# A change to a kernel

A Trainium2 kernel in Tile. Each change is traced through the code before it is run; then its result is given, and at the end why.

## The inputs

From the reference program:

~~~python
D_MODEL = 1024
BATCH = 1
SEQ = 1024
DEPTH = 1
FOX_HEAD_DIM = 64
FOX_HEADS = (D_MODEL // 2) // FOX_HEAD_DIM
FOX_WIDTH = FOX_HEADS * FOX_HEAD_DIM
RET_HEAD_DIM = 128
RET_HEADS = (D_MODEL - FOX_WIDTH) // RET_HEAD_DIM
RET_WIDTH = RET_HEADS * RET_HEAD_DIM
MIX_WIDTH = FOX_WIDTH + RET_WIDTH
D_FF = 256 * int(math.ceil(8 * D_MODEL / 3 / 256))
CONV_WIDTH = 3
Q_BLOCK = 128
RET_CHUNK = 128
ROPE_BASE = 10000.0
LN_EPS = 1e-5
GN_EPS = 1e-6
ALPHA = (2 * DEPTH) ** 0.25
BETA = (8 * DEPTH) ** -0.25
IN_SIZES = [FOX_WIDTH, FOX_WIDTH, FOX_WIDTH, FOX_HEADS,
            RET_WIDTH, RET_WIDTH, RET_WIDTH, RET_WIDTH]
IN_COLS = sum(IN_SIZES)
IN_SPLITS = [int(v) for v in np.cumsum(IN_SIZES)[:-1]]
kernel_name = "fox_retnet_hymba_deepnorm_adaln_layer"
_drawn_inputs = setup_inputs
def setup_inputs(seed: int = 0) -> dict:
    key = jax.random.key(seed)
    ks = jax.random.split(key, 16)
    f32 = jnp.float32
    x = jax.random.normal(ks[0], (BATCH, SEQ, D_MODEL), f32)
    c = jax.random.normal(ks[1], (BATCH, D_MODEL), f32)
    w_ada = jax.random.normal(ks[2], (DEPTH, D_MODEL, 6 * D_MODEL), f32) * D_MODEL ** -0.5
    b_ada = 0.01 * jax.random.normal(ks[3], (DEPTH, 6 * D_MODEL), f32)
    col_scale = np.ones((IN_COLS,), np.float32)
    fv0 = 2 * FOX_WIDTH
    col_scale[fv0:fv0 + FOX_WIDTH] = BETA
    rv0 = 3 * FOX_WIDTH + FOX_HEADS + 2 * RET_WIDTH
    col_scale[rv0:rv0 + RET_WIDTH] = BETA
    w_in = (jax.random.normal(ks[4], (DEPTH, D_MODEL, IN_COLS), f32)
            * D_MODEL ** -0.5 * jnp.asarray(col_scale))
    b_f = 2.0 + 0.1 * jax.random.normal(ks[5], (DEPTH, FOX_HEADS), f32)
    w_out = jax.random.normal(ks[6], (DEPTH, MIX_WIDTH, D_MODEL), f32) * MIX_WIDTH ** -0.5 * BETA
    ln1_g = 1.0 + 0.02 * jax.random.normal(ks[7], (DEPTH, D_MODEL), f32)
    ln1_b = 0.02 * jax.random.normal(ks[8], (DEPTH, D_MODEL), f32)
    w_up = jax.random.normal(ks[9], (DEPTH, D_MODEL, 2 * D_FF), f32) * D_MODEL ** -0.5 * BETA
    conv_w = jax.random.normal(ks[10], (DEPTH, CONV_WIDTH, 2 * D_FF), f32) * CONV_WIDTH ** -0.5
    conv_b = 0.02 * jax.random.normal(ks[11], (DEPTH, 2 * D_FF), f32)
    w_down = jax.random.normal(ks[12], (DEPTH, D_FF, D_MODEL), f32) * D_FF ** -0.5 * BETA
    ln2_g = 1.0 + 0.02 * jax.random.normal(ks[13], (DEPTH, D_MODEL), f32)
    ln2_b = 0.02 * jax.random.normal(ks[14], (DEPTH, D_MODEL), f32)
    return {"x": x, "c": c, "w_ada": w_ada, "b_ada": b_ada, "w_in": w_in,
            "b_f": b_f, "w_out": w_out, "ln1_g": ln1_g, "ln1_b": ln1_b,
            "w_up": w_up, "conv_w": conv_w, "conv_b": conv_b, "w_down": w_down,
            "ln2_g": ln2_g, "ln2_b": ln2_b}
def setup_inputs(seed=0):
    import zlib
    import numpy as np
    out = dict(_drawn_inputs(seed))
    spreads = {}
    factors = {'b_ada': 8.0,
     'b_f': 64.0,
     'ln1_g': 7.872,
     'ln1_b': 8.283,
     'conv_b': 8.0,
     'ln2_g': 7.517,
     'ln2_b': 7.871}
    for name, (base, spread) in spreads.items():
        noise = np.random.default_rng([zlib.crc32(name.encode()), seed]).standard_normal(out[name].shape)
        drawn = base * np.exp(spread * noise) if base else spread * noise
        out[name] = __import__('jax').numpy.asarray(drawn.astype(out[name].dtype))
    for name, factor in factors.items():
        out[name] = (out[name] * factor).astype(out[name].dtype)
    return out
~~~

## The kernel

This version passes the check below.

~~~python
from contextlib import ExitStack
import concourse.bass as bass
import concourse.tile as tile
from concourse import mybir
from concourse.masks import make_identity
from concourse._compat import with_exitstack
F32 = mybir.dt.float32
F32R = mybir.dt.float32r
BF16 = mybir.dt.bfloat16
I32 = mybir.dt.int32
AF = mybir.ActivationFunctionType
ALU = mybir.AluOpType
P = 128
S = 1024
D = 1024
NT = S // P
ND = D // P
FH = 8
RH = 4
DFF = 2816
NFF = DFF // P
ALPHA = 2.0 ** 0.25
LN_EPS = 1e-5
GN_EPS = 1e-6
BIG = 1e30
@with_exitstack
def kernel_body(
    ctx: ExitStack,
    tc: tile.TileContext,
    x: bass.AP,
    xT: bass.AP,
    cT: bass.AP,
    ada1: bass.AP,
    ada2: bass.AP,
    b_cols: bass.AP,
    b_rows: bass.AP,
    w_ret: bass.AP,
    w_v: bass.AP,
    b_f: bass.AP,
    w_qk: bass.AP,
    w_out: bass.AP,
    ln1_cols: bass.AP,
    ln_rows: bass.AP,
    w_up: bass.AP,
    conv: bass.AP,
    w_down: bass.AP,
    trig: bass.AP,
    decay: bass.AP,
    rcols: bass.AP,
    out: bass.AP,
):
    nc = tc.nc
    PS = bass.MemoryType.PSUM
    cp = ctx.enter_context(tc.tile_pool(name="cp", bufs=1))
    sp = ctx.enter_context(tc.tile_pool(name="sp", bufs=1))
    dp = ctx.enter_context(tc.tile_pool(name="dp", bufs=1, space=bass.MemoryType.DRAM))
    NB = {"H": 16, "VM": 10, "R": 3, "X": 16, "S": 2, "T": 4}
    def slot(tag, shape, dtype, name):
        return sp.tile(shape, dtype, tag=tag, bufs=NB[tag], name=name)
    def tmp(shape, dtype, name):
        return sp.tile(shape, dtype, tag="T", bufs=4, name=name)
    def small(shape, name):
        return sp.tile(shape, F32, tag="s", bufs=24, name=name)
    def f(ap):
        return ap.bitcast(F32)
    ident = cp.tile([P, P], F32, tag="ident", name="ident")
    make_identity(nc, ident)
    identb = cp.tile([P, P], BF16, tag="identb", name="identb")
    nc.vector.tensor_copy(identb, ident)
    ones = cp.tile([P, P], F32, tag="ones", name="ones")
    nc.vector.memset(ones, 1.0)
    maskb = cp.tile([P, P], BF16, tag="maskb", name="maskb")
    nc.gpsimd.memset(maskb, 0.0)
    nc.gpsimd.affine_select(
        out=maskb, in_=maskb, pattern=[[-1, P]], compare_op=ALU.is_ge,
        fill=BIG, base=0, channel_multiplier=1,
    )
    tri = cp.tile([P, P], F32, tag="tri", name="tri")
    nc.gpsimd.memset(tri, 1.0)
    nc.gpsimd.affine_select(
        out=tri, in_=tri, pattern=[[1, P]], compare_op=ALU.is_ge,
        fill=0.0, base=0, channel_multiplier=-1,
    )
    cs = cp.tile([P, ND], F32, tag="cs", name="cs")
    nc.sync.dma_start(cs, cT)
    bcol = cp.tile([P, 4, ND], F32, tag="bcol", name="bcol")
    nc.sync.dma_start(bcol, b_cols)
    cse = small([P, ND], "cse")
    nc.scalar.activation(cse, cs, AF.Exp, scale=-1.0)
    nc.vector.tensor_scalar(out=cse, in0=cse, scalar1=1.0, scalar2=None, op0=ALU.add)
    nc.vector.reciprocal(cse, cse)
    nc.vector.tensor_tensor(out=cs, in0=cs, in1=cse, op=ALU.mult)
    for i in (0, 2):
        nc.vector.tensor_scalar(
            out=bcol[:, i, :], in0=bcol[:, i, :], scalar1=1.0, scalar2=None, op0=ALU.add
        )
    mod2 = cp.tile([P, 2, ND], F32, tag="mod2", name="mod2")
    g_row = cp.tile([P, D], F32, tag="g_row", name="g_row")
    def rsqrt(y, t, n, name):
        nc.vector.tensor_scalar(
            out=y.bitcast(I32), in0=t.bitcast(I32), scalar1=-0.5,
            scalar2=float(0x5F3759DF), op0=ALU.mult, op1=ALU.add,
        )
        w = small([P, n], f"w{name}")
        for _ in range(3):
            if n == 1:
                nc.vector.scalar_tensor_tensor(
                    out=w, in0=y, scalar=t, in1=y, op0=ALU.mult, op1=ALU.mult
                )
            else:
                nc.vector.tensor_tensor(out=w, in0=y, in1=y, op=ALU.mult)
                nc.vector.tensor_tensor(out=w, in0=w, in1=t, op=ALU.mult)
            nc.vector.tensor_scalar(
                out=w, in0=w, scalar1=-0.5, scalar2=1.5, op0=ALU.mult, op1=ALU.add
            )
            nc.vector.tensor_tensor(out=y, in0=y, in1=w, op=ALU.mult)
    ps = ctx.enter_context(tc.tile_pool(name="ps", bufs=1, space=PS))
    def bank2(name):
        return ps.tile([P, 1024], F32, tag="A", bufs=2, name=name)
    def bank(name):
        return ps.tile([P, 512], F32, tag="B", bufs=4, name=name)
    def bcast_rows(src, n):
        return bass.AP(tensor=src.tensor, offset=src.offset, ap=[[0, P], [1, n]])
    gates = dp.tile([2, D], F32, tag="gates", name="gates")
    def mod_part(m, k, st):
        if k == 0:
            st["acc"] = slot("VM", [P, D], F32, f"macc{m}")
        acc = st["acc"]
        a = st["a"]
        if k == 0:
            nc.vector.tensor_scalar(
                out=acc, in0=a, scalar1=cs[:, 0:1], scalar2=None, op0=ALU.mult
            )
        else:
            nc.vector.scalar_tensor_tensor(
                out=acc, in0=a, scalar=cs[:, k:k + 1], in1=acc,
                op0=ALU.mult, op1=ALU.add,
            )
    def mod_end(m, acc):
        if m < 2:
            pt = bank(f"mc{m}")
            for j in range(ND):
                nc.tensor.matmul(
                    pt[:, j:j + 1], acc[:, j * P:(j + 1) * P], ones[:, 0:1],
                    start=True, stop=True,
                )
            nc.vector.tensor_tensor(
                out=mod2[:, m, :], in0=pt[:, :ND], in1=bcol[:, 2 + m, :], op=ALU.add
            )
            return
        row = slot("R", [1, D], F32, f"grow{m}")
        nc.sync.dma_start(row, b_rows[m - 2:m - 1, :])
        for n in range(2):
            sl = slice(n * 512, (n + 1) * 512)
            pt = bank(f"mr{m}_{n}")
            nc.tensor.matmul(pt[0:1, :], ones[:, 0:1], acc[:, sl], start=True, stop=True)
            nc.vector.tensor_tensor(
                out=row[:, sl], in0=row[:, sl], in1=pt[0:1, :], op=ALU.add
            )
        nc.sync.dma_start(gates[m - 2:m - 1, :], row)
    hhi, hlo = [], []
    def ret_w(h, j, raw):
        tag = "X" if h % 2 == 0 else "VM"
        w = slot(tag, [P, 2, 512], F32R, f"wr{h}_{j}")
        nc.scalar.copy(w[:, 0, :], raw)
        nc.gpsimd.tensor_tensor(
            out=w[:, 1, :], in0=raw, in1=f(w[:, 0, :]), op=ALU.subtract
        )
        return w
    def three(pt, ahi, alo, whi, wlo, start, stop):
        nc.tensor.matmul(pt, ahi, whi, start=start, stop=False)
        nc.tensor.matmul(pt, ahi, wlo, start=False, stop=False)
        nc.tensor.matmul(pt, alo, whi, start=False, stop=stop)
    fa = [bank2(f"fa{i}") for i in range(2)]
    first = [fa[0][:, :512], fa[0][:, 512:], fa[1][:, :512], fa[1][:, 512:]]
    first += [bank(f"fb{i}") for i in range(3)]
    w0 = []
    mod1 = cp.tile([P, ND, 2], F32, tag="mod1", name="mod1")
    def h_slice(j):
        a = [slot("VM", [P, 4, 256], F32, f"ada1_{j}_{k}") for k in range(2)]
        for k in range(2):
            nc.sync.dma_start(a[k], ada1[j, :, 4 * k:4 * k + 4, :])
        xt = slot("X", [P, S], F32, f"xt{j}")
        nc.sync.dma_start(xt, xT[j * P:(j + 1) * P, :])
        raw = slot("R", [P, 512], F32, f"wrr0_{j}")
        nc.sync.dma_start(raw, w_ret[0, :, j, :])
        acc = tmp([P, 256], F32, f"acc1_{j}")
        for k in range(ND):
            src = a[k // 4][:, k % 4, :]
            if k == 0:
                nc.vector.tensor_scalar(
                    out=acc, in0=src, scalar1=cs[:, 0:1], scalar2=None, op0=ALU.mult
                )
            else:
                nc.vector.scalar_tensor_tensor(
                    out=acc, in0=src, scalar=cs[:, k:k + 1], in1=acc,
                    op0=ALU.mult, op1=ALU.add,
                )
        return acc, xt, raw
    def h_mod(j, acc, xt, raw):
        pt = bank(f"m1_{j}")
        for i in range(2):
            nc.tensor.matmul(
                pt[:, i:i + 1], acc[:, i * P:(i + 1) * P], ones[:, 0:1],
                start=True, stop=True,
            )
            nc.scalar.activation(
                mod1[:, j, i:i + 1], pt[:, i:i + 1], AF.Identity, bias=bcol[:, i, j:j + 1]
            )
        nc.scalar.activation(
            xt, xt, AF.Identity, scale=mod1[:, j, 0:1], bias=mod1[:, j, 1:2]
        )
        hi = slot("H", [P, S], F32R, f"hhi{j}")
        lo = slot("H", [P, S], F32R, f"hlo{j}")
        nc.scalar.copy(hi, xt)
        nc.gpsimd.tensor_tensor(out=lo, in0=xt, in1=f(hi), op=ALU.subtract)
        hhi.append(hi)
        hlo.append(lo)
        w0.append(ret_w(0, j, raw))
    hs = [h_slice(0), h_slice(1)]
    h_mod(0, *hs[0])
    for j in range(ND):
        if j + 2 < ND:
            hs.append(h_slice(j + 2))
        hi, lo = hhi[j], hlo[j]
        for c in range(7):
            if c == 3 and j + 1 < ND:
                h_mod(j + 1, *hs[j + 1])
            t = hi[:, c * P:(c + 1) * P]
            nc.tensor.matmul(first[c], t, w0[j][:, 0, :], start=(j == 0), stop=False)
            nc.tensor.matmul(first[c], t, w0[j][:, 1, :], start=False, stop=False)
        for c in range(7):
            nc.tensor.matmul(first[c], lo[:, c * P:(c + 1) * P], w0[j][:, 0, :],
                             start=False, stop=(j == ND - 1))
    tr = slot("S", [P, 2, NT, 64], F32, "trig")
    nc.sync.dma_start(tr, trig)
    dec = slot("S", [P, RH, P], F32, "dec")
    nc.sync.dma_start(dec, decay)
    rc = cp.tile([P, 3, RH], F32, tag="rc", name="rc")
    nc.sync.dma_start(rc, rcols)
    mixR = dp.tile([RH, P, S], F32, tag="mixR", name="mixR")
    def ret_load(h, j, ws):
        raw = slot("R", [P, 2, 512], F32, f"wrr{h}_{j}")
        nc.sync.dma_start(raw, w_ret[h, :, j:j + 2, :])
        ws.append(ret_w(h, j, raw[:, 0, :]))
        ws.append(ret_w(h, j + 1, raw[:, 1, :]))
    def ret_proj(h, c, ws, part, pt):
        if part == 0:
            pt = bank2(f"rp{h}_{c}")[:, :512]
        for j in range(4 * part, 4 * part + 4):
            three(pt, hhi[j][:, c * P:(c + 1) * P], hlo[j][:, c * P:(c + 1) * P],
                  ws[j][:, 0, :], ws[j][:, 1, :], j == 0, j == ND - 1)
        return pt
    def ret_evac(h, c, pt, st):
        row = st["st"][c // 2][:, c % 2, :]
        nc.scalar.copy(row, pt)
        qk = row[:, 0:256].rearrange("p (a b d) -> p a b d", a=2, b=2)
        cos = tr[:, 0, c, :]
        sb = tr[:, 1, c, :].unsqueeze(1).to_broadcast([P, 2, 64])
        t2 = tmp([P, 2, 2, 64], F32, f"rt{h}_{c}")
        nc.gpsimd.tensor_tensor(out=t2[:, :, 0, :], in0=qk[:, :, 1, :], in1=sb, op=ALU.mult)
        nc.gpsimd.tensor_tensor(out=t2[:, :, 1, :], in0=qk[:, :, 0, :], in1=sb, op=ALU.mult)
        nc.vector.tensor_tensor(
            out=qk, in0=qk, in1=cos.unsqueeze(1).unsqueeze(1).to_broadcast([P, 2, 2, 64]),
            op=ALU.mult,
        )
        nc.vector.tensor_tensor(
            out=qk[:, :, 0, :], in0=qk[:, :, 0, :], in1=t2[:, :, 0, :], op=ALU.subtract
        )
        nc.vector.tensor_tensor(
            out=qk[:, :, 1, :], in0=qk[:, :, 1, :], in1=t2[:, :, 1, :], op=ALU.add
        )
    def ret_a(h, c, st):
        row = st["st"][c // 2][:, c % 2, :]
        pq = bank(f"pq{h}_{c}")
        nc.tensor.transpose(pq[:, 0:128], row[:, 0:P], ident)
        nc.tensor.transpose(pq[:, 128:256], row[:, P:2 * P], ident)
        qkT = tmp([P, 256], F32, f"qkT{h}_{c}")
        nc.scalar.copy(qkT, pq[:, 0:256])
        st["qkT", c] = qkT
        if c < NT - 1:
            kz = sp.tile([P, P], F32, tag="kz", bufs=1, name=f"kz{h}_{c}")
            nc.vector.tensor_scalar(
                out=kz, in0=row[:, P:2 * P], scalar1=rc[:, 0, h:h + 1], scalar2=None,
                op0=ALU.mult,
            )
            st["kz"] = kz
    def ret_b(h, c, st):
        row = st["st"][c // 2][:, c % 2, :]
        qkT, v = st["qkT", c], row[:, 2 * P:3 * P]
        pS = bank(f"pS{h}_{c}")
        nc.tensor.matmul(pS[:, 0:128], qkT[:, 128:256], qkT[:, 0:128], start=True, stop=True)
        if c < NT - 1:
            nc.tensor.matmul(pS[:, 128:256], st["kz"], v, start=True, stop=True)
        sT = sp.tile([P, P], F32, tag="sT", bufs=1, name=f"sT{h}_{c}")
        nc.vector.tensor_tensor(out=sT, in0=pS[:, 0:128], in1=dec[:, h, :], op=ALU.mult)
        st["sT"] = sT
        if c < NT - 1:
            R = sp.tile([P, P], F32, tag="Rs", bufs=2, name=f"R{h}_{c}")
            if c == 0:
                nc.vector.tensor_copy(R, pS[:, 128:256])
            else:
                nc.vector.scalar_tensor_tensor(
                    out=R, in0=st["R"][-1], scalar=rc[:, 1, h:h + 1], in1=pS[:, 128:256],
                    op0=ALU.mult, op1=ALU.add,
                )
            st["R"].append(R)
    def ret_c(h, c, st):
        row = st["st"][c // 2][:, c % 2, :]
        q, k, v, g = (row[:, i * P:(i + 1) * P] for i in range(4))
        po = bank(f"po{h}_{c}")
        nc.tensor.matmul(po[:, 0:128], st["sT"], v, start=True, stop=(c == 0))
        if c > 0:
            nc.tensor.matmul(
                po[:, 0:128], st["qkT", c][:, 0:128], st["R"][c - 1], start=False, stop=True
            )
        bs = small([P, 6], f"bs{h}_{c}")
        nc.vector.bn_stats(out=bs, in_=po[:, 0:128])
        nc.scalar.copy(q, po[:, 0:128])
        nc.vector.bn_aggr(out=st["mv"][:, c, :], in_=bs)
        nc.scalar.activation(k, g, AF.Exp, scale=-1.0)
        nc.vector.tensor_scalar(out=k, in0=k, scalar1=1.0, scalar2=None, op0=ALU.add)
        nc.vector.reciprocal(k, k)
        nc.vector.tensor_tensor(out=g, in0=g, in1=k, op=ALU.mult)
    def ret_norm(h, st):
        t = small([P, NT], f"gt{h}")
        nc.vector.tensor_scalar(
            out=t, in0=st["mv"][:, :, 1], scalar1=rc[:, 2, h:h + 1], scalar2=None,
            op0=ALU.mult,
        )
        nc.vector.tensor_scalar(
            out=t, in0=t, scalar1=rc[:, 2, h:h + 1], scalar2=GN_EPS,
            op0=ALU.mult, op1=ALU.add,
        )
        r = small([P, NT], f"gr{h}")
        rsqrt(r, t, NT, f"g{h}")
        nc.vector.tensor_scalar(
            out=r, in0=r, scalar1=rc[:, 2, h:h + 1], scalar2=None, op0=ALU.mult
        )
        for c in range(NT):
            row = st["st"][c // 2][:, c % 2, :]
            o, g = row[:, 0:P], row[:, 3 * P:4 * P]
            nc.vector.tensor_scalar(
                out=o, in0=o, scalar1=st["mv"][:, c, 0:1], scalar2=r[:, c:c + 1],
                op0=ALU.subtract, op1=ALU.mult,
            )
            nc.gpsimd.tensor_tensor(out=o, in0=o, in1=g, op=ALU.mult)
    def ret_out(h, st):
        for half in range(2):
            pt = bank(f"py{h}_{half}")
            for i in range(4):
                c = half * 4 + i
                nc.tensor.transpose(
                    pt[:, i * P:(i + 1) * P], st["st"][c // 2][:, c % 2, 0:P], ident
                )
            for q in range(2):
                yt = tmp([P, 256], F32, f"yt{h}_{half}_{q}")
                nc.scalar.copy(yt, pt[:, q * 256:(q + 1) * 256])
                s0 = half * 512 + q * 256
                nc.sync.dma_start(mixR[h, :, s0:s0 + 256], yt)
    wv = []
    def v_load(j):
        raw = slot("R", [P, 2, 520], F32, f"wvr{j}")
        nc.sync.dma_start(raw, w_v[:, j:j + 2, :])
        for i in range(2):
            w = slot("X", [P, 2, 520], F32R, f"wv{j + i}")
            nc.scalar.copy(w[:, 0, :], raw[:, i, :])
            nc.gpsimd.tensor_tensor(
                out=w[:, 1, :], in0=raw[:, i, :], in1=f(w[:, 0, :]), op=ALU.subtract
            )
            wv.append(w)
    sts = []
    def ret_state(h):
        sts.append({
            "st": [slot("X", [P, 2, 512], F32, f"rst{h}_{i}") for i in range(4)],
            "mv": sp.tile([P, NT, 2], F32, tag="mv", bufs=2, name=f"mv{h}"),
            "R": [],
        })
    mst = {}
    items = []
    for n in range(RH * NT):
        items.append((n, ret_a, n))
        if n > 0:
            items.append((n, ret_c, n - 1))
            if n % NT == 0:
                items.append((n, ret_norm, n - 1))
            if n % NT == 2:
                items.append((n, ret_out, n - 3))
        items.append((n, ret_b, n))
    last = RH * NT - 1
    items += [(last, ret_c, last), (last, ret_norm, last), (last + 5, ret_out, last)]
    items = [t for t in items if t[2] >= 0]
    def emit(m, count):
        if items and m - items[0][0] >= 2:
            count += 2
        while count > 0 and items and items[0][0] <= m:
            _, fn, n = items.pop(0)
            h, c = divmod(n, NT)
            if fn in (ret_norm, ret_out):
                fn(h, sts[h])
            else:
                fn(h, c, sts[h])
                count -= 1
    def mod_load(n):
        m, k = divmod(n, ND)
        if m < 4:
            mst["next"] = slot("R", [P, D], F32, f"ada2_{m}_{k}")
            nc.sync.dma_start(mst["next"], ada2[m, k])
    def mod_piece(n):
        m, k = divmod(n, ND)
        if m < 4:
            mst["a"] = mst["next"]
            mod_load(n + 1)
            mod_part(m, k, mst)
            if k == ND - 1:
                mod_end(m, mst["acc"])
    ret_state(0)
    for c in range(7):
        ret_evac(0, c, first[c], sts[0])
    ws, nws = w0, []
    for j in range(0, ND, 2):
        ret_load(1, j, nws)
    mod_load(0)
    for m in range(NT - 1, RH * NT):
        h, c = divmod(m, NT)
        if c == 0:
            ret_state(h)
            ws, nws = nws, []
        pt = ret_proj(h, c, ws, 0, None)
        emit(m - 1, 2)
        ret_proj(h, c, ws, 1, pt)
        ret_evac(h, c, pt, sts[h])
        emit(m - 1, 1)
        if m >= NT:
            mod_piece(m - NT)
        if h > 0 and 3 <= c < 7:
            if h < RH - 1:
                ret_load(h + 1, 2 * (c - 3), nws)
            else:
                v_load(2 * (c - 3))
    def fox_w(h):
        raw = slot("R", [P, ND, P], F32, f"wqkr{h}")
        nc.sync.dma_start(raw, w_qk[h])
        whi = slot("X", [P, ND, P], F32R, f"wqh{h}")
        wlo = slot("X", [P, ND, P], F32R, f"wql{h}")
        nc.scalar.copy(whi, raw)
        nc.gpsimd.tensor_tensor(out=wlo, in0=raw, in1=f(whi), op=ALU.subtract)
        return whi, wlo
    bfb = cp.tile([P, FH], F32, tag="bfb", name="bfb")
    nc.sync.dma_start(bfb, bcast_rows(b_f, FH))
    L = cp.tile([P, NT, FH], F32, tag="L", name="L")
    V2 = [slot("VM", [P, NT, P], F32R, f"V2_{h}") for h in range(FH)]
    cum_d = dp.tile([64, P], F32, tag="cum_d", name="cum_d")
    def v_proj(c, n):
        n0, n1 = (0, 256) if n == 0 else (256, 520)
        pt = bank2(f"vp{c}_{n}") if c % 2 else bank(f"vp{c}_{n}")
        for j in range(ND):
            three(pt[:, :n1 - n0], hhi[j][:, c * P:(c + 1) * P],
                  hlo[j][:, c * P:(c + 1) * P],
                  wv[j][:, 0, n0:n1], wv[j][:, 1, n0:n1], j == 0, j == ND - 1)
        if n == 1:
            nc.vector.tensor_tensor(
                out=L[:, c, :], in0=pt[:, 256:264], in1=bfb, op=ALU.add
            )
        for i in range(4):
            h = 4 * n + i
            a, b = (0, 64) if h % 2 == 0 else (64, 0)
            nc.scalar.copy(V2[h][:, c, a:a + 64], pt[:, i * 64:(i + 1) * 64])
            nc.vector.tensor_tensor(
                out=V2[h][:, c, b:b + 64], in0=pt[:, i * 64:(i + 1) * 64],
                in1=f(V2[h][:, c, a:a + 64]), op=ALU.subtract,
            )
    def lt(name):
        return sp.tile([P, NT, FH], F32, tag="lt", bufs=4, name=name)
    def log_forget():
        e = lt("le")
        nc.scalar.activation(e, L, AF.Abs)
        nc.scalar.activation(e, e, AF.Exp, scale=-1.0)
        z = lt("lz")
        nc.vector.tensor_scalar(out=z, in0=e, scalar1=2.0, scalar2=None, op0=ALU.add)
        nc.vector.reciprocal(z, z)
        nc.vector.tensor_tensor(out=z, in0=z, in1=e, op=ALU.mult)
        z2 = lt("lz2")
        nc.vector.tensor_tensor(out=z2, in0=z, in1=z, op=ALU.mult)
        nc.vector.tensor_scalar(
            out=e, in0=z2, scalar1=1.0 / 17.0, scalar2=1.0 / 15.0, op0=ALU.mult, op1=ALU.add
        )
        for k in (13, 11, 9, 7, 5, 3, 1):
            nc.vector.tensor_tensor(out=e, in0=e, in1=z2, op=ALU.mult)
            nc.vector.tensor_scalar(
                out=e, in0=e, scalar1=1.0 / k, scalar2=None, op0=ALU.add
            )
        nc.vector.scalar_tensor_tensor(
            out=e, in0=e, scalar=2.0, in1=z, op0=ALU.mult, op1=ALU.mult
        )
        nc.vector.tensor_scalar(out=L, in0=L, scalar1=0.0, scalar2=None, op0=ALU.min)
        nc.vector.tensor_tensor(out=L, in0=L, in1=e, op=ALU.subtract)
        Lp = lt("lp")
        nc.vector.memset(Lp[:, 0, :], 0.0)
        for c in range(1, NT):
            nc.vector.tensor_tensor(
                out=Lp[:, c, :], in0=Lp[:, c - 1, :], in1=L[:, c - 1, :], op=ALU.add
            )
        return Lp
    def cum_forget(Lp):
        pc = bank("pcum")
        nc.tensor.matmul(pc[:, :64], tri, L.rearrange("p c h -> p (c h)"),
                         start=True, stop=False)
        nc.tensor.matmul(pc[:, :64], ones, Lp.rearrange("p c h -> p (c h)"),
                         start=False, stop=True)
        cum = lt("cum")
        cumr = cum.rearrange("p c h -> p (c h)").rearrange("p (h c) -> p h c", h=FH)
        nc.vector.tensor_copy(cumr, pc[:, :64].rearrange("p (c h) -> p h c", h=FH))
        return cum
    def cum_store(cum):
        pc = bank("pcumT")
        nc.tensor.transpose(pc[:64, :P], cum.rearrange("p c h -> p (c h)"), ident)
        cumT = tmp([64, P], F32, "cumT")
        nc.vector.tensor_copy(cumT, pc[:64, :P])
        nc.sync.dma_start(cum_d, cumT)
    for q in range(2 * NT):
        n, c = 1 - q // NT, q % NT
        v_proj(c, n)
        emit(RH * NT + q, 2)
        if q % 2 == 0:
            mod_piece(RH * NT - NT + q // 2)
        if q == 3:
            w = fox_w(0)
        if q == 9:
            Lp = log_forget()
        if q == 11:
            cum = cum_forget(Lp)
            nw = fox_w(1)
        if q == 12:
            cum_store(cum)
    mixF = {}
    def fox_alloc(h):
        t = {n: slot("X", [P, S], F32R, f"{n}{h}") for n in ("qh", "ql", "ks")}
        t["nb"] = slot("X", [P, S], F32, f"nb{h}")
        nc.sync.dma_start(t["nb"], bass.AP(
            tensor=cum_d.tensor, offset=cum_d.offset + h * S, ap=[[0, P], [1, S]]))
        return t
    def fox_proj(h, w, T, t, part):
        whi, wlo = w
        qh, ql, ks = T["qh"], T["ql"], T["ks"]
        sl = slice(t * 512, (t + 1) * 512)
        if part == 0:
            T["pt"] = bank(f"qk{h}_{t}")
        pt = T["pt"]
        for j in (2 * part, 2 * part + 1):
            nc.tensor.matmul(pt, whi[:, j, :], hhi[j][:, sl], start=(j == 0), stop=False)
            nc.tensor.matmul(pt, whi[:, j, :], hlo[j][:, sl], start=False, stop=False)
            nc.tensor.matmul(
                pt, wlo[:, j, :], hhi[j][:, sl], start=False, stop=(j == ND - 1)
            )
        if part == 3:
            nc.scalar.activation(qh[:64, sl], pt[:64], AF.Copy, scale=-0.125)
            nc.vector.scalar_tensor_tensor(
                out=ql[:64, sl], in0=pt[:64], scalar=-0.125, in1=f(qh[:64, sl]),
                op0=ALU.mult, op1=ALU.subtract,
            )
            nc.scalar.copy(ks[:64, sl], pt[64:])
            nc.vector.tensor_tensor(
                out=ks[64:, sl], in0=pt[64:], in1=f(ks[:64, sl]), op=ALU.subtract
            )
            nc.scalar.copy(qh[64:, sl], f(qh[:64, sl]))
            nc.vector.tensor_copy(ql[64:, sl], f(ql[:64, sl]))
    def fox_scores(h, i, T):
        qh, ql, ks, nb = T["qh"], T["ql"], T["ks"], T["nb"]
        span = (i + 1) * P
        if (h * NT + i) % 3 == 2 and h < FH - 1:
            Ssb = slot("R", [P, S], F32, f"S{h}_{i}")
        else:
            Ssb = slot("S", [P, S], F32, f"S{h}_{i}")
        cuts = [(0, min(max(span, 256), 512))]
        if span > 512:
            cuts.append((512, max(span, 768)))
        mn = small([P, 1], f"mn{h}_{i}")
        qs = slice(i * P, (i + 1) * P)
        pt = bank2(f"ps{h}_{i}")
        for k0, k1 in cuts:
            last = k0 <= i * P < k1
            nc.tensor.matmul(pt[:, k0:k1], qh[:, qs], ks[:, k0:k1], start=True, stop=False)
            nc.tensor.matmul(pt[:, k0:k1], ql[:, qs], ks[:, k0:k1],
                             start=False, stop=not last)
            if last:
                nc.tensor.matmul(pt[:, i * P:(i + 1) * P], identb, maskb,
                                 start=False, stop=True)
        nc.vector.tensor_tensor_reduce(
            out=Ssb[:, :span], in0=pt[:, :span], in1=nb[:, :span], scale=1.0, scalar=3e38,
            op0=ALU.add, op1=ALU.min, accum_out=mn,
        )
        den = small([P, 1], f"dn{h}_{i}")
        nc.scalar.activation(
            Ssb[:, :span], Ssb[:, :span], AF.Exp, scale=-1.0, bias=mn, accum_out=den,
        )
        nc.vector.reciprocal(den, den)
        nc.gpsimd.tensor_tensor(
            out=Ssb[:, :span], in0=Ssb[:, :span], in1=den.to_broadcast([P, span]),
            op=ALU.mult,
        )
        return Ssb
    PT = {}
    def fox_turn(h, i, Ssb):
        g, qo = divmod(i, 2)
        nkb = 2 * g + 2
        if qo == 0:
            PT[h, g] = [[slot("X", [P, 4, 256], F32R, f"pt{h}_{g}_{t}_{u}") for u in range(2)]
                        for t in range((nkb + 3) // 4)]
            for u in range(2):
                nc.gpsimd.memset(
                    f(PT[h, g][(nkb - 1) // 4][u][:, (nkb - 1) % 4, 0:128]), 0.0)
        for t in range((i + 4) // 4):
            kbs = range(4 * t, min(4 * t + 4, i + 1))
            n = len(kbs)
            pt = bank(f"pt{h}_{i}_{t}")
            for kb in kbs:
                nc.tensor.transpose(
                    pt[:, (kb % 4) * P:(kb % 4 + 1) * P], Ssb[:, kb * P:(kb + 1) * P], ident
                )
            src = pt[:, :n * P].rearrange("p (k q) -> p k q", q=P)
            dh = PT[h, g][t][0][:, :n, qo * P:(qo + 1) * P]
            dl = PT[h, g][t][1][:, :n, qo * P:(qo + 1) * P]
            nc.scalar.copy(dh, src)
            nc.vector.tensor_tensor(out=dl, in0=src, in1=f(dh), op=ALU.subtract)
    def fox_pv(h, g):
        odd = h % 2
        nkb = 2 * g + 2
        pts = PT.pop((h, g))
        pv = bank(f"pv{h}_{g}")
        for kb in range(nkb):
            for u in range(2):
                nc.tensor.matmul(
                    pv[:, :256], V2[h][:, kb, :], pts[kb // 4][u][:, kb % 4, :],
                    start=(kb == 0 and u == 0), stop=(kb == nkb - 1 and u == 1),
                )
        a, b = (0, 64) if not odd else (64, 0)
        dst = mixF[h // 4, g // 2][a:a + 64, (h // 2) % 2, (g % 2) * 256:(g % 2) * 256 + 256]
        nc.scalar.copy(dst, pv[b:b + 64, :256])
        nc.vector.tensor_tensor(out=dst, in0=pv[a:a + 64, :256], in1=dst, op=ALU.add)
    lnc = cp.tile([P, 2, ND], F32, tag="lnc", name="lnc")
    nc.sync.dma_start(lnc, ln1_cols)
    AB = cp.tile([P, 2, ND], F32, tag="AB", name="AB")
    nc.vector.tensor_tensor(out=AB, in0=lnc, in1=mod2[:, 0:1, :].to_broadcast([P, 2, ND]),
                            op=ALU.mult)
    nc.vector.tensor_tensor(out=AB[:, 1, :], in0=AB[:, 1, :], in1=mod2[:, 1, :], op=ALU.add)
    def ln_stats(acc, nm):
        bs = small([P, 2, 6], f"lbs{nm}")
        for n in range(2):
            nc.vector.bn_stats(out=bs[:, n, :], in_=acc[:, n * 512:(n + 1) * 512])
        mv = small([P, 2], f"lmv{nm}")
        nc.vector.bn_aggr(out=mv, in_=bs)
        t = small([P, 1], f"lt{nm}")
        nc.vector.tensor_scalar(out=t, in0=mv[:, 1:2], scalar1=LN_EPS, scalar2=None, op0=ALU.add)
        r = small([P, 1], f"lr{nm}")
        rsqrt(r, t, 1, f"l{nm}")
        return mv[:, 0:1], r
    def layer_norm_(acc, nm):
        mu, r = ln_stats(acc, nm)
        nb_ = small([P, 1], f"lnb{nm}")
        nc.vector.scalar_tensor_tensor(
            out=nb_, in0=mu, scalar=-1.0, in1=r, op0=ALU.mult, op1=ALU.mult
        )
        nc.scalar.activation(acc, acc, AF.Identity, scale=r, bias=nb_)
    accs = []
    h2 = {}
    lrow = {}
    def residual(i):
        if i % 4 == 0:
            for k in range(2):
                lrow[k] = slot("X" if i == 0 else "H", [P, D], F32, f"lrow{k}_{i}")
                nc.sync.dma_start(lrow[k], bcast_rows(ln_rows[k], D))
                nc.scalar.activation(lrow[k], lrow[k], AF.Copy, scale=ALPHA)
        nc.gpsimd.tensor_tensor(out=accs[i], in0=accs[i], in1=lrow[0], op=ALU.mult)
        nc.gpsimd.tensor_tensor(out=accs[i], in0=accs[i], in1=lrow[1], op=ALU.add)
    def h2_tiles(i):
        half, q0 = i // 4, (i % 4) * P
        acc = accs[i]
        if i % 4 == 0:
            for jp in range(4):
                for u in range(2):
                    h2[jp, half, u] = slot("X", [P, 2, 512], F32R, f"h2_{jp}_{half}_{u}")
        for q in range(2):
            pt = bank(f"nT{i}_{q}")
            for b in range(4):
                j = 4 * q + b
                nc.tensor.transpose(pt[:, b * P:(b + 1) * P], acc[:, j * P:(j + 1) * P], ident)
            for jp in range(2 * q, 2 * q + 2):
                t_ = tmp([P, 2, P], F32, f"hf{i}_{jp}")
                for b in range(2):
                    j = 2 * jp + b
                    nc.scalar.activation(
                        t_[:, b, :], pt[:, (j % 4) * P:(j % 4 + 1) * P], AF.Identity,
                        scale=AB[:, 0, j:j + 1], bias=AB[:, 1, j:j + 1],
                    )
                dh = h2[jp, half, 0][:, :, q0:q0 + P]
                nc.vector.tensor_copy(dh, t_)
                nc.vector.tensor_tensor(
                    out=h2[jp, half, 1][:, :, q0:q0 + P], in0=t_, in1=f(dh), op=ALU.subtract
                )
    wo, wraw = {}, {}
    WO = (4, 5, 6, 7, 0, 1, 2, 3)
    def wo_load(m):
        wraw[m] = slot("X", [P, D], F32, f"wor{m}")
        nc.sync.dma_start(wraw[m], w_out[m * P:(m + 1) * P, :])
    def wo_split(m):
        raw = wraw[m]
        hi = slot("H", [P, D], F32R, f"woh{m}")
        lo = slot("H", [P, D], F32R, f"wol{m}")
        nc.scalar.copy(hi, raw)
        eng = nc.gpsimd if m % 2 == 0 else nc.vector
        eng.tensor_tensor(out=lo, in0=raw, in1=f(hi), op=ALU.subtract)
        wo[m] = (hi, lo)
    sos, mxs, ops = {}, {}, {}
    def op_load(i):
        acc = slot("VM", [P, D], F32, f"acc{i}")
        nc.sync.dma_start(acc, x[i * P:(i + 1) * P, :])
        accs.append(acc)
        so = slot("S", [P, S], F32, f"so{i}")
        sos[i] = so
        nc.sync.dma_start(
            so[:, 0:512].rearrange("p (h s) -> p h s", h=RH),
            mixR[:, :, i * P:(i + 1) * P].rearrange("h d s -> d h s"),
        )
    def op_split(i, m4):
        half, q0 = i // 4, (i % 4) * P
        s_ = slot("R", [P, 2, 4, P], F32R, f"mxs{i}_{m4}")
        for k in range(2):
            if m4 == 0:
                src = mixF[k, half][:, :, q0:q0 + P]
            else:
                src = sos[i][:, 256 * k:256 * k + 256].rearrange("p (h s) -> p h s", h=2)
            nc.scalar.copy(s_[:, 0, 2 * k:2 * k + 2, :], src)
            nc.vector.tensor_tensor(
                out=s_[:, 1, 2 * k:2 * k + 2, :], in0=src,
                in1=f(s_[:, 0, 2 * k:2 * k + 2, :]), op=ALU.subtract,
            )
        mxs[i, m4] = s_
    def op_mm(i, m4):
        if m4 == 1:
            ops[i] = bank2(f"op{i}")
        s_ = mxs[i, m4]
        for n in range(2):
            sl = slice(n * 512, (n + 1) * 512)
            for m in range(4 * m4, 4 * m4 + 4):
                three(ops[i][:, sl], s_[:, 0, m % 4, :], s_[:, 1, m % 4, :],
                      wo[m][0][:, sl], wo[m][1][:, sl], m == 4, m == 3)
    def op_end(i):
        acc, t_ = accs[i], sos[i][:, 512:1024]
        for n in range(2):
            sl = slice(n * 512, (n + 1) * 512)
            nc.vector.tensor_tensor(out=t_, in0=ops[i][:, sl], in1=g_row[:, sl], op=ALU.mult)
            nc.vector.scalar_tensor_tensor(
                out=acc[:, sl], in0=acc[:, sl], scalar=ALPHA, in1=t_,
                op0=ALU.mult, op1=ALU.add,
            )
        layer_norm_(acc, f"a{i}")
    LAG = 2
    T = {0: fox_alloc(0)}
    for t in range(2):
        for part in range(4):
            fox_proj(0, w, T[0], t, part)
    Sb = {}
    for s_ in range(FH * NT + LAG + 1):
        h, i = divmod(s_, NT)
        if h < FH:
            if i == 0:
                if h % 4 == 0:
                    for half in range(2):
                        mixF[h // 4, half] = slot("VM", [P, 2, 512], F32, f"mixF{h // 4}_{half}")
                w = nw
                if h + 1 < FH:
                    T[h + 1] = fox_alloc(h + 1)
            Sb[s_] = fox_scores(h, i, T[h])
            if i == NT - 1 and h + 2 < FH:
                nw = fox_w(h + 2)
        r = s_ - LAG - 1
        if r >= 0 and r % 2 == 1:
            fox_pv(r // NT, (r % NT) // 2)
        r = s_ - LAG
        if 0 <= r < FH * NT:
            fox_turn(r // NT, r % NT, Sb.pop(r))
        if h + 1 < FH:
            fox_proj(h + 1, w, T[h + 1], i // 4, i % 4)
        elif h == FH - 1:
            if i == 0:
                for m in WO:
                    wo_load(m)
                nc.sync.dma_start(g_row, bcast_rows(gates[0], D))
            wo_split(WO[i])
            if i == 6:
                for q in range(2):
                    op_load(q)
                    op_split(q, 1)
        elif s_ == FH * NT:
            for q in range(2):
                op_mm(q, 1)
    for i in range(NT):
        op_split(i, 0)
        op_mm(i, 0)
        op_end(i)
        if i + 2 < NT:
            op_load(i + 2)
            op_split(i + 2, 1)
        if 1 <= i < NT - 1:
            op_mm(i + 1, 1)
        if i > 0:
            h2_tiles(i - 1)
            if i - 1 < 4:
                residual(i - 1)
    def up_w(m, tag="R"):
        raw = slot(tag, [P, ND, P], F32, f"wur{m}")
        nc.sync.dma_start(raw, w_up[m])
        hi = slot("H", [P, ND, P], F32R, f"wuh{m}")
        lo = slot("H", [P, ND, P], F32R, f"wul{m}")
        nc.scalar.copy(hi, raw)
        nc.vector.tensor_tensor(out=lo, in0=raw, in1=f(hi), op=ALU.subtract)
        return hi, lo
    cw = cp.tile([P, 2 * NFF, 4], F32, tag="cw", name="cw")
    nc.sync.dma_start(cw, conv)
    def up_half(m, w, pt, t):
        whi, wlo = w
        o = pt[:, t * 512:(t + 1) * 512]
        for j in range(ND):
            hh = h2[j // 2, t, 0][:, j % 2, :]
            hl = h2[j // 2, t, 1][:, j % 2, :]
            nc.tensor.matmul(o, whi[:, j, :], hh, start=(j == 0), stop=False)
            nc.tensor.matmul(o, whi[:, j, :], hl, start=False, stop=False)
            nc.tensor.matmul(o, wlo[:, j, :], hh, start=False, stop=(j == ND - 1))
    def conv3(m, pt):
        y = slot("VM" if m < NFF else "S", [P, S], F32, f"y{m}")
        nc.scalar.activation(y, pt, AF.Identity, scale=cw[:, m, 2:3], bias=cw[:, m, 3:4])
        nc.vector.scalar_tensor_tensor(
            out=y[:, 1:], in0=pt[:, :S - 1], scalar=cw[:, m, 1:2], in1=y[:, 1:],
            op0=ALU.mult, op1=ALU.add,
        )
        nc.vector.scalar_tensor_tensor(
            out=y[:, 2:], in0=pt[:, :S - 2], scalar=cw[:, m, 0:1], in1=y[:, 2:],
            op0=ALU.mult, op1=ALU.add,
        )
        return y
    def up(ff):
        ys = []
        for u in range(2):
            m = u * NFF + ff
            pt = bank2(f"up{m}")
            for t in range(2):
                up_half(m, uw[ff][u], pt, t)
            ys.append(conv3(m, pt))
        return ys
    def geglu(ff, ya, yb):
        nc.scalar.activation(ya, ya, AF.Gelu)
        nc.vector.tensor_tensor(out=ya, in0=ya, in1=yb, op=ALU.mult)
        gh = slot("H", [P, S], F32R, f"gh{ff}")
        gl = slot("H", [P, S], F32R, f"gl{ff}")
        nc.scalar.copy(gh, ya)
        nc.vector.tensor_tensor(out=gl, in0=ya, in1=f(gh), op=ALU.subtract)
        gs[ff] = (gh, gl)
    def down_w(ff):
        tag = "X" if ff >= NFF - 3 else "H"
        raw = slot("R", [P, D], F32, f"wdr{ff}")
        nc.sync.dma_start(raw, w_down[ff * P:(ff + 1) * P, :])
        nc.gpsimd.tensor_tensor(out=raw, in0=raw, in1=g_row, op=ALU.mult)
        hi = slot(tag, [P, D], F32R, f"wdh{ff}")
        lo = slot(tag, [P, D], F32R, f"wdl{ff}")
        nc.scalar.copy(hi, raw)
        nc.vector.tensor_tensor(out=lo, in0=raw, in1=f(hi), op=ALU.subtract)
        wd[ff] = (hi, lo)
    def down_tile(i, ffs, sums=None):
        for n in range(2):
            sl = slice(n * 512, (n + 1) * 512)
            pt = bank(f"dn{i}_{n}_{ffs[0]}")
            for q, ff in enumerate(ffs):
                gh, gl = gs[ff]
                three(pt, gh[:, i * P:(i + 1) * P], gl[:, i * P:(i + 1) * P],
                      wd[ff][0][:, sl], wd[ff][1][:, sl], q == 0, q == len(ffs) - 1)
            if sums is None:
                nc.vector.tensor_tensor(
                    out=accs[i][:, sl], in0=accs[i][:, sl], in1=pt, op=ALU.add
                )
            else:
                nc.vector.tensor_tensor_reduce(
                    out=accs[i][:, sl], in0=accs[i][:, sl], in1=pt, scale=1.0,
                    scalar=(0.0 if n == 0 else sums[:, 0:1]), op0=ALU.add, op1=ALU.add,
                    accum_out=sums[:, n:n + 1],
                )
    def finish1(i):
        nmu = small([P, 1], f"fm{i}")
        nc.vector.tensor_scalar(
            out=nmu, in0=fin[i][:, 1:2], scalar1=-1.0 / D, scalar2=None, op0=ALU.mult
        )
        sq = slot("S", [P, D], F32, f"fsq{i}")
        ss = small([P, 1], f"fs{i}")
        nc.scalar.activation(sq, accs[i], AF.Square, bias=nmu, accum_out=ss)
        nc.scalar.activation(ss, ss, AF.Sqrt, scale=1.0 / D, bias=epsc)
        fin[i] = (nmu, ss)
    def finish2(i):
        nmu, r = fin[i]
        nc.vector.reciprocal(r, r)
        nc.vector.tensor_tensor(out=nmu, in0=nmu, in1=r, op=ALU.mult)
        nc.scalar.activation(accs[i], accs[i], AF.Identity, scale=r, bias=nmu)
        eng = nc.gpsimd if i < NT - 1 else nc.vector
        eng.tensor_tensor(out=accs[i], in0=accs[i], in1=fr[0], op=ALU.mult)
    def finish3(i):
        nc.vector.tensor_tensor(out=accs[i], in0=accs[i], in1=fr[1], op=ALU.add)
        nc.sync.dma_start(out[i * P:(i + 1) * P, :], accs[i])
    gs, wd, fr = {}, {}, []
    uw = {0: (up_w(0), up_w(NFF, "S"))}
    p0 = [bank2(f"up{m}") for m in (0, NFF)]
    for u in range(2):
        up_half(u * NFF, uw[0][u], p0[u], 0)
    h2_tiles(NT - 1)
    nc.sync.dma_start(g_row, bcast_rows(gates[1], D))
    for u in range(2):
        up_half(u * NFF, uw[0][u], p0[u], 1)
    y0 = [conv3(u * NFF, p0[u]) for u in range(2)]
    def up_w2(ff):
        if ff < NFF:
            uw[ff] = (up_w(ff), up_w(NFF + ff))
    up_w2(1)
    geglu(0, *y0)
    for i in range(4, NT):
        residual(i)
    down_w(0)
    def up_step(ff):
        ys = up(ff)
        up_w2(ff + 1)
        geglu(ff, *ys)
    chunks = [[0]] + [[a, a + 1] for a in range(1, NFF - 3, 2)] + [[NFF - 3, NFF - 2, NFF - 1]]
    for ci, ffs in enumerate(chunks[:-1]):
        nxt = chunks[ci + 1]
        for ff in ffs[1:]:
            up_step(ff)
        up_step(nxt[0])
        if len(nxt) == 3:
            up_step(nxt[1])
            up_step(nxt[2])
        for i in range(NT):
            down_tile(i, ffs)
        for ff in nxt:
            down_w(ff)
    for k in range(2):
        r_ = slot("H", [P, D], F32, f"frow{k}")
        nc.sync.dma_start(r_, bcast_rows(ln_rows[2 + k], D))
        fr.append(r_)
    epsc = cp.tile([P, 1], F32, tag="epsc", name="epsc")
    nc.vector.memset(epsc, LN_EPS)
    fin = {}
    for i in range(NT + 2):
        if i < NT:
            fin[i] = small([P, 2], f"fsum{i}")
            down_tile(i, chunks[-1], fin[i])
            finish1(i)
        if 0 <= i - 1 < NT:
            finish2(i - 1)
        if i >= 2:
            finish3(i - 2)
def _tables():
    import numpy as np
    f32 = np.float32
    pos = np.arange(S, dtype=f32)
    inv = np.power(f32(10000.0), -np.arange(0, P, 2, dtype=f32) / f32(P)).astype(f32)
    ang = pos[:, None] * inv[None, :]
    t = np.stack([np.cos(ang), np.sin(ang)]).astype(f32)
    trig = t.reshape(2, NT, P, 64).transpose(2, 0, 1, 3)
    h = np.arange(RH, dtype=np.float64)
    lg = np.log1p(-np.exp2(-5.0 - h))
    i = np.arange(P, dtype=np.float64)
    sc = P ** -0.5
    m = np.exp(-(i[:, None] + 1.0) * lg[None, :]) * sc
    dec = np.where(i[:, None, None] <= i[None, None, :], m[:, :, None], 0.0)
    zeta = np.exp((P - 1.0 - i)[:, None] * lg[None, :]) * sc
    gch = np.broadcast_to(np.exp(P * lg)[None, :], (P, RH))
    xi = np.exp((i + 1.0)[:, None] * lg[None, :])
    rc = np.stack([zeta, gch, xi], axis=1)
    return trig.astype(f32), dec.astype(f32), rc.astype(f32)
def kernel(**inputs):
    import numpy as np
    import concourse.bacc as _bacc
    from concourse.bass_utils import run_bass_kernel_spmd as _run
    a = {k: np.asarray(v) for k, v in inputs.items()}
    x = a["x"][0]
    w_ada = a["w_ada"][0].reshape(ND, P, 6, D)
    b_ada = a["b_ada"][0].reshape(6, D)
    w_in = a["w_in"][0]
    cols = b_ada.reshape(6, ND, P).transpose(2, 0, 1)
    trig, dec, rc = _tables()
    sc_sh = w_ada[:, :, [1, 0], :].reshape(ND, P, 2, ND, P)
    qk = np.stack([w_in[:, 0:512].reshape(D, FH, 64), w_in[:, 512:1024].reshape(D, FH, 64)], axis=2)
    r4 = np.stack([w_in[:, 1544 + 512 * k:2056 + 512 * k].reshape(D, RH, P) for k in range(4)], axis=2)
    arrs = {
        "x": x,
        "xT": x.T,
        "cT": a["c"][0].reshape(ND, P).T,
        "ada1": sc_sh.transpose(3, 1, 0, 2, 4).reshape(ND, P, ND, 256),
        "ada2": w_ada[:, :, [4, 3, 2, 5], :].transpose(2, 0, 1, 3),
        "b_cols": cols[:, [1, 0, 4, 3], :],
        "b_rows": b_ada[[2, 5]],
        "w_ret": r4.reshape(ND, P, RH, 512).transpose(2, 1, 0, 3),
        "w_v": w_in[:, 1024:1544].reshape(ND, P, 520).transpose(1, 0, 2),
        "b_f": a["b_f"][0],
        "w_qk": qk.reshape(ND, P, FH, P).transpose(2, 1, 0, 3),
        "w_out": a["w_out"][0],
        "ln1_cols": np.stack([a["ln1_g"][0], a["ln1_b"][0]]).reshape(2, ND, P).transpose(2, 0, 1),
        "ln_rows": np.stack([a["ln1_g"][0], a["ln1_b"][0], a["ln2_g"][0], a["ln2_b"][0]]),
        "w_up": a["w_up"][0].reshape(ND, P, 2 * NFF, P).transpose(2, 1, 0, 3),
        "conv": np.concatenate([a["conv_w"][0], a["conv_b"]]).reshape(4, 2 * NFF, P).transpose(2, 1, 0),
        "w_down": a["w_down"][0],
        "trig": trig,
        "decay": dec,
        "rcols": rc,
    }
    nc = _bacc.Bacc("TRN2", target_bir_lowering=False, num_devices=1)
    arrays, args = {}, []
    for name, v in arrs.items():
        v = np.ascontiguousarray(v)
        arrays[f"in_{name}_dram"] = v
        args.append(nc.dram_tensor(f"in_{name}_dram", v.shape, mybir.dt.from_np(v.dtype), kind="ExternalInput").ap())
    args.append(nc.dram_tensor("out_0_dram", (S, D), F32, kind="ExternalOutput").ap())
    with tile.TileContext(nc) as tc:
        kernel_body(tc, *args)
    r = _run(nc, [arrays], core_ids=[0])
    return r.results[0]["out_0_dram"].reshape(1, S, D)
~~~

## The check

Each version is built for the chip and then run in the instruction-level simulator with its race detector on. The run must end, and the outputs must be finite and agree with the reference within bounds. A version can fail by a data race, a semaphore race, a deadlock, NaN or inf, wrong values, a read of memory that it has not written, or a refusal by the build. The simulator fills memory that was never written with NaN and refuses most reads of bytes that still belong to an earlier tile. Tile gives a tile its slot at its first write; tiles of one tag take their slots in the order in which the code first writes them, while other ready work may be reordered; a deadlock over slots is found when the kernel is built.

## Change 1, to the kernel above

~~~diff
--- before.py
+++ after.py
@@ -217,15 +217,16 @@
         hhi.append(hi)
         hlo.append(lo)
         w0.append(ret_w(0, j, raw))
-    hs = [h_slice(0), h_slice(1)]
+    hs = [h_slice(0), h_slice(1), h_slice(2)]
     h_mod(0, *hs[0])
+    h_mod(1, *hs[1])
     for j in range(ND):
-        if j + 2 < ND:
-            hs.append(h_slice(j + 2))
+        if j + 3 < ND:
+            hs.append(h_slice(j + 3))
         hi, lo = hhi[j], hlo[j]
         for c in range(7):
-            if c == 3 and j + 1 < ND:
-                h_mod(j + 1, *hs[j + 1])
+            if c == 3 and j + 2 < ND:
+                h_mod(j + 2, *hs[j + 2])
             t = hi[:, c * P:(c + 1) * P]
             nc.tensor.matmul(first[c], t, w0[j][:, 0, :], start=(j == 0), stop=False)
             nc.tensor.matmul(first[c], t, w0[j][:, 1, :], start=False, stop=False)
@@ -444,7 +445,11 @@
         whi = slot("X", [P, ND, P], F32R, f"wqh{h}")
         wlo = slot("X", [P, ND, P], F32R, f"wql{h}")
         nc.scalar.copy(whi, raw)
-        nc.gpsimd.tensor_tensor(out=wlo, in0=raw, in1=f(whi), op=ALU.subtract)
+        for q in range(2):
+            sl = slice(4 * q, 4 * q + 4)
+            nc.vector.tensor_tensor(
+                out=wlo[:, sl, :], in0=raw[:, sl, :], in1=f(whi[:, sl, :]), op=ALU.subtract
+            )
         return whi, wlo
     bfb = cp.tile([P, FH], F32, tag="bfb", name="bfb")
     nc.sync.dma_start(bfb, bcast_rows(b_f, FH))
@@ -608,7 +613,7 @@
             PT[h, g] = [[slot("X", [P, 4, 256], F32R, f"pt{h}_{g}_{t}_{u}") for u in range(2)]
                         for t in range((nkb + 3) // 4)]
             for u in range(2):
-                nc.gpsimd.memset(
+                nc.vector.memset(
                     f(PT[h, g][(nkb - 1) // 4][u][:, (nkb - 1) % 4, 0:128]), 0.0)
         for t in range((i + 4) // 4):
             kbs = range(4 * t, min(4 * t + 4, i + 1))
@@ -716,7 +721,7 @@
         acc = slot("VM", [P, D], F32, f"acc{i}")
         nc.sync.dma_start(acc, x[i * P:(i + 1) * P, :])
         accs.append(acc)
-        so = slot("S", [P, S], F32, f"so{i}")
+        so = slot("X" if i < 2 else "S", [P, S], F32, f"so{i}")
         sos[i] = so
         nc.sync.dma_start(
             so[:, 0:512].rearrange("p (h s) -> p h s", h=RH),
@@ -757,9 +762,8 @@
         layer_norm_(acc, f"a{i}")
     LAG = 2
     T = {0: fox_alloc(0)}
-    for t in range(2):
-        for part in range(4):
-            fox_proj(0, w, T[0], t, part)
+    for part in range(4):
+        fox_proj(0, w, T[0], 0, part)
     Sb = {}
     for s_ in range(FH * NT + LAG + 1):
         h, i = divmod(s_, NT)
@@ -768,11 +772,12 @@
                 if h % 4 == 0:
                     for half in range(2):
                         mixF[h // 4, half] = slot("VM", [P, 2, 512], F32, f"mixF{h // 4}_{half}")
+            if i == 4:
                 w = nw
                 if h + 1 < FH:
                     T[h + 1] = fox_alloc(h + 1)
             Sb[s_] = fox_scores(h, i, T[h])
-            if i == NT - 1 and h + 2 < FH:
+            if i == 5 and h + 2 < FH:
                 nw = fox_w(h + 2)
         r = s_ - LAG - 1
         if r >= 0 and r % 2 == 1:
@@ -780,28 +785,34 @@
         r = s_ - LAG
         if 0 <= r < FH * NT:
             fox_turn(r // NT, r % NT, Sb.pop(r))
-        if h + 1 < FH:
-            fox_proj(h + 1, w, T[h + 1], i // 4, i % 4)
-        elif h == FH - 1:
-            if i == 0:
-                for m in WO:
-                    wo_load(m)
-                nc.sync.dma_start(g_row, bcast_rows(gates[0], D))
-            wo_split(WO[i])
-            if i == 6:
-                for q in range(2):
-                    op_load(q)
-                    op_split(q, 1)
-        elif s_ == FH * NT:
+        if h < FH and i < 4:
+            fox_proj(h, w, T[h], 1, i)
+        elif h + 1 < FH:
+            fox_proj(h + 1, w, T[h + 1], 0, i - 4)
+        if h == FH - 1 and i == 0:
             for q in range(2):
-                op_mm(q, 1)
+                op_load(q)
+                op_split(q, 1)
+            for m in WO:
+                wo_load(m)
+            nc.sync.dma_start(g_row, bcast_rows(gates[0], D))
+        if h == FH - 1 and i >= 4:
+            wo_split(WO[i - 4])
+        if s_ == FH * NT:
+            op_mm(0, 1)
+        if s_ == FH * NT + 1:
+            op_mm(1, 1)
+            for m in WO[4:]:
+                wo_split(m)
+            op_split(0, 0)
     for i in range(NT):
-        op_split(i, 0)
         op_mm(i, 0)
-        op_end(i)
+        if i + 1 < NT:
+            op_split(i + 1, 0)
         if i + 2 < NT:
             op_load(i + 2)
             op_split(i + 2, 1)
+        op_end(i)
         if 1 <= i < NT - 1:
             op_mm(i + 1, 1)
         if i > 0:
@@ -946,15 +957,15 @@
     epsc = cp.tile([P, 1], F32, tag="epsc", name="epsc")
     nc.vector.memset(epsc, LN_EPS)
     fin = {}
-    for i in range(NT + 2):
+    for i in range(NT + 3):
         if i < NT:
             fin[i] = small([P, 2], f"fsum{i}")
             down_tile(i, chunks[-1], fin[i])
             finish1(i)
         if 0 <= i - 1 < NT:
             finish2(i - 1)
-        if i >= 2:
-            finish3(i - 2)
+        if i >= 3:
+            finish3(i - 3)
 def _tables():
     import numpy as np
     f32 = np.float32
~~~

### Trace

1. The hunks, in order.
- a. Prologue: three `h_slice` calls ahead, `h_mod` two ahead. Tags VM (10), X (16), R (3), T (4), H (16), PSUM tag B (4).
- b. `fox_w`: `wlo` written by VectorE in two halves.
- c. `fox_turn`: the memset of `PT` moves to VectorE.
- d. `so0`, `so1` move from S to X.
- e. `fox_proj`: half 1 of head h at i<4, half 0 of head h+1 at i≥4; `fox_alloc` at i=4, `fox_w` at i=5. R, X, B.
- f. Head 7: `op_load` and `op_split(q, 1)` at i=0, `wo_split` at i=4..7 and s=65, `op_mm` split. VM, R, X, H, PSUM tag A (2).
- g. Output loop: `op_split(i + 1, 0)` and `op_split(i + 2, 1)` come before `op_end(i)`.
- h. `finish3` runs one trip later.

2. Hunk a, tag B. Three slots hold `fb0..2` for the whole loop, leaving one for `m1_j`. The first write of `fb0` (`first[4]`) comes at j=0, c=4, after `m1_0`, `m1_1`, `m1_2`. Each `m1_j` is freed by its two activations, which need only `bcol` and the bank. One slot is enough.

3. Hunk a, tags R and T. `wrr0_0..2` fill R. `h_mod(0)` and `h_mod(1)` read raws 0 and 1 before `h_slice(3)` asks for a slot. At j=1 `wrr0_4` is written with raw 3 live, raw 2 having been read at j=0, c=3. At most 3 are live. The `acc1` tiles follow the same pattern within 4 slots.

4. Hunk a, X, VM and indices. `ret_w(0, j)` uses X since h=0: at most 8 weights plus 3 `xt`, under 16. VM `ada1` tiles are read inside `h_slice`. `hhi[j]` for j≥2 comes from `h_mod(j)` at trip j−2. `hs[j + 2]` was appended at trip j−1 or in the prologue. The last call is `h_mod(7)` at j=5, so every index exists in time.

5. Hunks b and c. All operands are SBUF tiles starting at partition 0, and the slices 0:4 and 4:8 cover all 8 rows of `wlo`. Does a VectorE write to an F32R tile need a special form? `up_w` has `nc.vector.tensor_tensor(out=lo, in0=raw, in1=f(hi))` with an F32R output, and the operand types here are identical. The memset writes through the F32 view `f(...)` and covers the same 128 columns as before.

6. Hunk e, weights. Before the loop `w = fox_w(0)` and `nw = fox_w(1)`. At h=0, i<4, `w` is still head 0 for `fox_proj(0, w, T[0], 1, i)`. At i=4, `w = nw` gives head 1, and at i=5 `nw = fox_w(2)`. At h=1, i<4, `w` is head 1, which matches. At h=7, i=4, `w = nw` reassigns head 7 and is not used again.

7. Hunk e, reads of unwritten columns. Does a score read half 1 before it is written? For i=3, span=512 and `cuts=[(0,512)]`, with `qs` = 384:512, all in half 0. For i=4 the cut (512,768) is added, and part 3 of half 1 was issued at the end of trip i=3. `T["pt"]` is reset at each part 0. The reads are covered.

8. Hunk f, VM. `acc0` and `acc1` are now first written at s=56. `V2_0..7` take 8 slots and `V2_h` dies at the last `fox_pv(h)`, at r=8h+7, s=8h+10. At s=56, V2_0..5 are dead (head 5 ends at s=50). Live are V2_6, V2_7, four `mixF` and two `acc`: 8 of 10. VM has room.

9. Hunk f, tag R in head 7. `fox_scores` uses R only for `h < FH - 1`, when (8h+i)%3==2. The last is s=53, freed by `fox_turn` at s=55. `wqkr7` comes at s=53 and is read at once. At s=56 `mxs0_1` and `mxs1_1` take two slots, freed by `op_mm(0, 1)` at s=64 and `op_mm(1, 1)` at s=65. `mxs0_0` at s=65 has a slot. Its sources `mixF[k, 0]` include head 7, g=0, written at s=60.

10. Hunk f, X at s=56. Live:
- T[7]: `nb7`, `qh7`, `ql7`, `ks7` (4);
- `wqh7`, `wql7` (2), read until s=59;
- PT[6,3] (4), first written at s=56 (r=54) and freed at s=58;
- `so0`, `so1` (2), held until `op_end`;
- `wor` ×8, unread until s=60 or s=65.

PT[6,2] dies at s=56 (r=53), before `fox_turn`. T[6] was last read at s=55. The sum is 4+2+4+2+8 = 20 against 16.

11. Can the excess wait? The first four, `wor4..7`, fit and make 16. `wor0..3` must wait for releases.
- PT[6,3] is freed by `fox_pv(6,3)`, which needs `fox_turn(6,6)` and `fox_turn(6,7)`. The qo=1 turn writes existing tiles and needs no new X. All four tiles are first written at qo=0, since i=6 gives t=0,1.
- `wqh7` and `wql7` are freed by `fox_proj`, which writes existing tiles.
- Tile may reorder ready work, so these releases free 6 slots and `wor0..3` take 4. Then 4+2+8 = 14 are held and 2 are free.

12. PT of head 7. PT[7,0] takes 2 slots at s=58 and dies at s=60. PT[7,1] takes 2 (nkb=4, one t) at s=60 and dies at s=62. PT[7,2] needs 4 at s=62. Releases come from `wo_split(4..7)` at s=60..63, each needing two H slots.
- `hhi` and `hlo` fill all 16 H slots and are last read by `fox_proj(7, ..., 1, 3)` at s=59, which depends on nothing later.
- So `wor4..7` are freed, leaving 4+2+4 = 10 held and 6 free. PT[7,2] fits.
- PT[7,3] needs 4 at s=64. PT[7,2] dies at s=64 before the turn, and T[7] died at s=63. X closes without a cycle.

13. Tags A and S near the end. `ps7_7` at s=63 is freed by its reduce. `op0` at s=64 and `op1` at s=65 take both slots, and `op_mm` with m4=1 reads `wo[4..7]`, split by s=63. `wo[0..3]` are split at s=65, before `op_mm(0, 0)`. In S, head 7 scores rotate through 2 slots with LAG 2: `S7_2` needs the turn of `S7_0`, which is written later in the code but needs only PT[7,0] and a bank. `so0` and `so1` are no longer in S.

14. Hunk g, R.
- i=0: `mxs0_0` is freed by `op_mm(0, 0)`, then `mxs1_0` and `mxs2_1` are written.
- i=1: `op_mm(1, 0)` frees `mxs1_0`. Then `mxs2_0` and `mxs3_1` join `mxs2_1`, which makes 3. `op_mm(2, 1)` takes the A slot of `op0`, already ended.
- i=2: `mxs2_0` is freed, and `mxs3_1`, `mxs3_0`, `mxs4_1` make 3.

The count holds at exactly 3.

15. Hunk g, S, VM and X.
- S: `so2` comes at i=0 and `so3` at i=1. `so4` at i=2 waits for `op_end(2)`, later in the code. That needs only `op2`, completed by `op_mm(2, 0)`, and `g_row`, so no cycle forms.
- VM: `acc0..5` and four `mixF` make 10 at i=3. Half 0 dies at `op_split(3, 0)` (i=2), so `acc6` and `acc7` fit.
- X: 16 `h2` tiles arrive after `so0`, `so1` and `lrow` are released, at i=5.

16. Hunk h. `finish3(i - 3)` runs for i=3..10 and covers tiles 0..7, each after its `finish2`. It allocates nothing.

17. Weighing. No data fault was found. The riskiest new point is the X oversubscription at s=56, where `wor0..3` wait on work written later. It is closed by `fox_pv(6,3)`, `fox_proj` of head 7 and `wo_split(WO[i - 4])`, none of which needs a new X slot. A slot deadlock remains the main residual risk. A pass is expected.

Verdict before the run: it passes the check (chance of passing: 75 in 100).

### Result

The version passed the check.

## Why change 1 passed

A near version deadlocked:

~~~text
DeadlockException: Deadlock detected!
Tile ps7_3_5590 (needed by I-5591, InstMatmult from kernel.py::584) is waiting for a slot of tag 'A' of pool 'ps' (bufs=2); all of that tag's slots are held by ps7_1_5515, ps7_2_5546.
Tile S7_1_5513 (needed by I-5519, InstCustomDveAnt from kernel.py::590) is waiting for a slot of tag 'S' of pool 'sp' (bufs=2); all of that tag's slots are held by so0_5480, so1_5489.
Tile mxs1_0_5910 (needed by I-5911, InstTensorCopy from kernel.py::734) is waiting for a slot of tag 'R' of pool 'sp' (bufs=3); all of that tag's slots are held by mxs0_0_5862, mxs0_1_5482, mxs1_1_5491.
[cut]
~~~

From that version to this one:

~~~diff
--- before.py
+++ after.py
@@ -446,5 +446,9 @@
         wlo = slot("X", [P, ND, P], F32R, f"wql{h}")
         nc.scalar.copy(whi, raw)
-        nc.gpsimd.tensor_tensor(out=wlo, in0=raw, in1=f(whi), op=ALU.subtract)
+        for q in range(2):
+            sl = slice(4 * q, 4 * q + 4)
+            nc.vector.tensor_tensor(
+                out=wlo[:, sl, :], in0=raw[:, sl, :], in1=f(whi[:, sl, :]), op=ALU.subtract
+            )
         return whi, wlo
     bfb = cp.tile([P, FH], F32, tag="bfb", name="bfb")
@@ -610,5 +614,5 @@
                         for t in range((nkb + 3) // 4)]
             for u in range(2):
-                nc.gpsimd.memset(
+                nc.vector.memset(
                     f(PT[h, g][(nkb - 1) // 4][u][:, (nkb - 1) % 4, 0:128]), 0.0)
         for t in range((i + 4) // 4):
@@ -718,5 +722,5 @@
         nc.sync.dma_start(acc, x[i * P:(i + 1) * P, :])
         accs.append(acc)
-        so = slot("S", [P, S], F32, f"so{i}")
+        so = slot("X" if i < 2 else "S", [P, S], F32, f"so{i}")
         sos[i] = so
         nc.sync.dma_start(
@@ -774,5 +778,5 @@
                     T[h + 1] = fox_alloc(h + 1)
             Sb[s_] = fox_scores(h, i, T[h])
-            if i == 3 and h + 2 < FH:
+            if i == 5 and h + 2 < FH:
                 nw = fox_w(h + 2)
         r = s_ - LAG - 1
@@ -954,5 +958,5 @@
     nc.vector.memset(epsc, LN_EPS)
     fin = {}
-    for i in range(NT + 2):
+    for i in range(NT + 3):
         if i < NT:
             fin[i] = small([P, 2], f"fsum{i}")
@@ -961,6 +965,6 @@
         if 0 <= i - 1 < NT:
             finish2(i - 1)
-        if i >= 2:
-            finish3(i - 2)
+        if i >= 3:
+            finish3(i - 3)
 def _tables():
     import numpy as np
~~~

The weakest place is the move of `op_load(q)` to `if h == FH - 1 and i == 0`, at s_=56, while head 7 still has scores to write. Every head 7 score tile comes from tag S, because the R branch requires `h < FH - 1`, and S has 2 slots. A `so` tile is last read in `op_end`, and `op_end(0)` follows `op_mm(0, 0)`, which needs `mixF` and so the scores of head 7.

The near version shows the cycle. Its message has `S7_1_5513` waiting for tag S, with both slots held by `so0_5480` and `so1_5489`. The wait of `ps7_3_5590` on tag A follows, since `ps7_1_5515` is freed only by the reduce that writes `S7_1`. The wait of `mxs1_0_5910` on tag R is likely downstream too. The build found the cycle, so no program came out.

The rule comes from the code and the message: a slot returns only after its tile's last access, read or write. `slot("X" if i < 2 else "S", [P, S], F32, f"so{i}")` keeps S free for the scores. X then has 20 claims on 16 slots at s_=56, but `fox_pv` of head 6 and `fox_proj` of head 7 free 6 without a new X tile. In the original kernel `op_load` ran at i=6, leaving only `S7_7`. It is written after `so0` and `so1` and could wait for `so0`, since `op_end(0)` needs from head 7 only g=0, whose scores were already written.

On a chip. No chip run of this version is shown, and a pass in the simulator leaves that open.

The trace in hindsight. Step 13 decided it: with `so0` and `so1` out of S, the head 7 scores rotate through 2 slots. Steps 10 to 12 closed the cost of that move in X, and the count of 20 against 16 is right.

Step 8 stands: at s=56 the recount gives V2_6, V2_7, four `mixF` and two `acc`, which is 8. Step 9 is false in "`wqkr7` comes at s=53": `fox_w(h + 2)` needs `h + 2 < FH`, so `fox_w(7)` runs at h=5, i=5, which is s=45. Step 15 is false in "make 10 at i=3": half 0 of `mixF` died at i=2, so 8 are live at i=3, and VM reaches 10 at i=5 with `acc7`. Step 15 also misplaces the `h2` tiles: eight arrive at i=1 in `h2_tiles(0)` and eight at i=5. None of these slips changes the outcome.

Step 11 rested on Tile letting `wor0..3` wait for later work, and the build settles that doubt. Step 5 leaned partly on the same form in `up_w`.

To carry over. When a load is moved earlier into a loop, find the last read of its tile and check whether the work leading to that read still needs slots of the same tag. If the tile changes tag, recount the new tag at the point of the move.
